# A change to a kernel

A Trainium2 kernel in Tile. Each change is traced through the code before it is run; then its result is given, and at the end why.

## The inputs

From the reference program:

~~~python
D_MODEL = 1024
BATCH = 1
SEQ = 512
DEPTH = 1
CHUNK = 64
MAX_STREAM_CHUNKS = 64
POOL_WINDOWS = (2, 4, 8, 16)
POOL_GROUPS = len(POOL_WINDOWS)
D_POOL = D_MODEL // 2
POOL_GW = D_POOL // POOL_GROUPS
D_CONV = D_MODEL // 2
CONV_WIDTH = 31
N_HEADS = 8
QK_NOPE = 64
QK_ROPE = 32
V_HEAD = 64
Q_LORA = 384
KV_LORA = 256
ROPE_THETA = 10000.0
Q_BLOCK = 128
N_BRANCH = 3
OFF_CONV = D_POOL
OFF_Q = OFF_CONV + 2 * D_CONV
OFF_KV = OFF_Q + Q_LORA
OFF_KR = OFF_KV + KV_LORA
OFF_GATE = OFF_KR + QK_ROPE
D_IN = OFF_GATE + N_BRANCH * D_MODEL
IN_SPLITS = (OFF_CONV, OFF_Q, OFF_KV, OFF_KR, OFF_GATE)
N_EXPERTS = 16
N_GROUPS = 4
EXPERTS_PER_GROUP = N_EXPERTS // N_GROUPS
TOPK_GROUPS = 1
TOP_K = 2
D_EXPERT = 512
MOE_BLOCK = 128
D_PLE = 256
DEEPNORM_ALPHA = (2 * DEPTH) ** 0.25
DEEPNORM_BETA = (8 * DEPTH) ** -0.25
LN_EPS = 1e-5
RMS_EPS = 1e-6
kernel_name = 'hybrid_pool_conv_mla_moe_deepnorm'
~~~

The reference program's inputs, by name, type and shape:

~~~text
x: float32 [1, 512, 1024]
p: float32 [1, 1, 512, 256]
positions: int32 [1, 512]
ln_in_g: float32 [1024]
ln_in_b: float32 [1024]
w_in: float32 [1, 1024, 5280]
b_gate: float32 [1, 3, 1024]
pool_w: float32 [1, 4, 128, 128]
pool_scale: float32 [1, 512]
pool_proj: float32 [1, 512, 1024]
conv_dw: float32 [1, 31, 512]
conv_b: float32 [1, 512]
conv_ln_g: float32 [1, 512]
conv_ln_b: float32 [1, 512]
conv_proj: float32 [1, 512, 1024]
q_norm_g: float32 [1, 384]
w_uq: float32 [1, 384, 768]
kv_norm_g: float32 [1, 256]
w_ukv: float32 [1, 256, 1024]
mla_proj: float32 [1, 512, 1024]
w_out: float32 [1, 1024, 1024]
ln1_g: float32 [1, 1024]
ln1_b: float32 [1, 1024]
w_router: float32 [1024, 16]
router_bias: float32 [16]
exp_w_up: float32 [1, 16, 1024, 1024]
exp_w_down: float32 [1, 16, 512, 1024]
ple_proj: float32 [1, 256, 1024]
ple_gate: float32 [1, 1024, 1024]
ln2_g: float32 [1, 1024]
ln2_b: float32 [1, 1024]
~~~

## The kernel

This version passes the check below. Parts that the changes do not touch are left out, as marked.

~~~python
import itertools
import math
from collections import deque
from contextlib import ExitStack
import concourse.bass as bass
import concourse.tile as tile
from concourse import mybir
from concourse._compat import with_exitstack
from concourse.masks import make_identity
F32 = mybir.dt.float32
F32R = mybir.dt.float32r
BF = mybir.dt.bfloat16
I32 = mybir.dt.int32
AF = mybir.ActivationFunctionType
OP = mybir.AluOpType
AX = mybir.AxisListType
PSUM = bass.MemoryType.PSUM
DRAM = bass.MemoryType.DRAM
P = 128
T = 512
D = 1024
KD = D // P
NT = T // P
NH = 8
E = 16
F = 512
CW = 31
ALPHA = 2.0 ** 0.25
LN_EPS = 1e-5
RMS_EPS = 1e-6
OFF_CONV = 512
OFF_Q = 1536
OFF_GATE = 2208
D_IN = 5280
PLO = (0, 240, 502, 764, 1024)
SCALE = 96 ** -0.5
NEG = -1e30
NU = 13
NV = 10
NR = 8
NS = 6
# ... lines 42 to 44 left out
LA = 3
LE = 15
GB_AT = 11
PLE_AT = (4, 9)
def sl(i, n=P):
    return slice(i * n, (i + 1) * n)
@with_exitstack
def trunk_kernel(ctx: ExitStack, tc: tile.TileContext, a, out, dbg=None):
    nc = tc.nc
    dbg = dbg or {}
    def pool(stack, name, side="left", **kw):
        return stack.enter_context(tc.tile_pool(name=name, bufs=1, side=side, reuse_waits="tile", **kw))
    const = pool(ctx, "const")
    small = pool(ctx, "small")
    ring = pool(ctx, "ring")
    psum = pool(ctx, "psum", space=PSUM)
    dram = pool(ctx, "dram", space=DRAM)
    mix, mrg, late, late2 = ExitStack(), ExitStack(), ExitStack(), ExitStack()
    pers = pool(ctx, "pers")
    gen = pool(mix, "gen")
    right = pool(mrg, "right", side="right")
    h_d = dram.tile([T, D], F32, name="h_d")
    h1_d = dram.tile([T, D], F32, name="h1_d")
    mg_d = dram.tile([D, T], F32, name="mg_d")
    th_d = dram.tile([D, T], F32, name="th_d")
    acc_d = dram.tile([T + P, D], F32, name="acc_d")
    def unit(name, shape, dt=F32R):
        return gen.tile([P] + list(shape), dt, name=name, tag="u", bufs=NU)
    def punit(name, shape, dt=F32R):
        return pers.tile([P] + list(shape), dt, name=name, tag="v", bufs=NV)
    def runit(name, shape, dt=F32R):
        return right.tile([P] + list(shape), dt, name=name, tag="r", bufs=NR)
    def wide(name, n=T, dt=F32):
        return gen.tile([P, n], dt, name=name, tag="s", bufs=NS)
    def keep2k(name, n=T, dt=F32):
        return gen.tile([P, n], dt, name=name, tag="zc", bufs=6)
    def tiny(name, n, bufs=3, dt=F32):
        return small.tile([P, n], dt, name=name, bufs=bufs)
    def acc(name):
        return psum.tile([P, 512], F32, name=name, tag="acc", bufs=4)
    def trp(name, dt=F32):
        return psum.tile([P, 512], dt, name=name, tag="tr", bufs=2)
    def rows(v, i0, n):
        return bass.AP(tensor=v.tensor, offset=v.offset + i0 * P, ap=[[P, n], [1, P]])
    def bcast(v, off, n):
        return bass.AP(tensor=v.tensor, offset=v.offset + off, ap=[[0, P], [1, n]])
    def tok(v, tt, n, w):
        return bass.AP(tensor=v.tensor, offset=v.offset + tt * P * w, ap=[[w, P], [1, n]])
    def wsrc(v, off, ld, nk, ncol):
        return bass.AP(tensor=v.tensor, offset=v.offset + off, ap=[[ld, P], [P * ld, nk], [1, ncol]])
    def split(raw, hi, lo, scale=None):
        if scale is None:
            nc.scalar.activation(hi, raw, AF.Copy)
            nc.vector.tensor_tensor(out=lo, in0=raw, in1=hi.bitcast(F32), op=OP.subtract)
        else:
            nc.scalar.activation(hi, raw, AF.Copy, scale=scale)
            nc.vector.scalar_tensor_tensor(out=lo, in0=raw, scalar=scale, in1=hi.bitcast(F32),
                                           op0=OP.mult, op1=OP.subtract)
    def mm3(o, lhs, rhs, first, last):
        nc.tensor.matmul(o, lhs[0], rhs[0], start=first, stop=False)
        nc.tensor.matmul(o, lhs[0], rhs[1], start=False, stop=False)
        nc.tensor.matmul(o, lhs[1], rhs[0], start=False, stop=last)
    ALL = slice(None)
    def pair(hl, *idx):
        return hl[0][idx], hl[1][idx]
    chunks = []
    ready = {}
    def want(key, name, off, ld, nk, ncol, alloc=None, gains=None):
        chunks.append((key, name, off, ld, nk, ncol, alloc, gains))
# ... lines 114 to 116 left out
    def raw_tile(key, shape):
        return gen.tile([P] + shape, F32, name="raw", tag="raw", bufs=3)
    def next_hl(nk, ncol):
        return [ring.tile([P, nk, ncol], F32R, name=n, tag=n, bufs=3) for n in ("whi", "wlo")]
    def emit_raw(i=None, alloc=None):
        i = len(raws) if i is None else i
        key, name, off, ld, nk, ncol = chunks[i][:6]
        pad = E if key[:2] == ("pg", 0) else 0
        raw = (alloc or raw_tile)(i, [nk, pad + ncol])
        if pad:
            nc.sync.dma_start(raw[:, :, :E], wsrc(a["w_router"], key[2] * 4 * P * E, E, nk, E))
        nc.sync.dma_start(raw[:, :, pad:], wsrc(a[name], off, ld, nk, ncol))
        raws[i] = raw
# ... lines 130 to 144 left out
    def take(key, ahead=2):
        i = next(i for i, c in enumerate(chunks) if c[0] == key)
        while emitted[0] < min(i + 1 + ahead, half_chunks):
            emit_chunk()
        while len(raws) < min(i + 4, half_chunks):
            emit_raw()
        return ready.pop(key)
    def junk(n):
        return gen.tile([P, D], BF, name="jk", tag="fa", bufs=1)[:, :n]
    def layer_stats(x, n):
        s1 = tiny("s1", 1)
        jk = junk(n)
        nc.scalar.activation(jk, x, AF.Copy, accum_out=s1)
# ... lines 158 to 160 left out
        jk = junk(n)
        nc.scalar.activation(jk, x, AF.Square, bias=nm, accum_out=s2)
# ... lines 163 to 167 left out
    def layer_norm(x, g, b, parts=1):
        nm, rs = layer_stats(x, D)
        w = D // parts
        nc.vector.scalar_tensor_tensor(out=x[:, :w], in0=x[:, :w], scalar=nm, in1=g[:, :w], op0=OP.add, op1=OP.mult)
        for i in range(parts):
            c = sl(i, w)
            if i:
                nc.vector.scalar_tensor_tensor(out=x[:, c], in0=x[:, c], scalar=nm, in1=g[:, c],
                                               op0=OP.add, op1=OP.mult)
            nc.vector.scalar_tensor_tensor(out=x[:, c], in0=x[:, c], scalar=rs, in1=b[:, c],
                                           op0=OP.mult, op1=OP.add)
    def load_gb(g, b, alloc):
        r = []
        for n, v in (("lng", g), ("lnb", b)):
            t = alloc(n, [D], F32)
            nc.sync.dma_start(t, bcast(v, 0, D))
            r.append(t)
        return r
    def dump(name, tt, src):
        if name in dbg:
            nc.gpsimd.dma_start(dbg[name][sl(tt), :], src)
    xt = []
    def load_x(tt):
        x = punit("xt", [D], F32)
        nc.sync.dma_start(x, tok(a["x"], tt, D, D))
        xt.append(x)
    load_x(0)
    gb_in = load_gb(a["ln_in_g"], a["ln_in_b"], punit)
    for tt in range(1, NT):
        load_x(tt)
    ident = const.tile([P, P], F32, name="ident")
    make_identity(nc, ident)
    mhalf = const.tile([P, 8], F32, name="mhalf")
    nc.vector.memset(mhalf, -0.5)
    warm = small.tile([P, 1], F32, name="warm", bufs=1)
# ... lines 203 to 214 left out
    def want_qkv(hf):
        want(("uq", hf, 0), "w_uq", 384 * hf, 768, 2, 384, gains=[("q_norm_g", 0), ("q_norm_g", 1)])
        want(("uq", hf, 1), "w_uq", 384 * hf + 2 * P * 768, 768, 1, 384, gains=[("q_norm_g", 2)])
        want(("ukv", hf), "w_ukv", 512 * hf, D, 2, 512, gains=[("kv_norm_g", 0), ("kv_norm_g", 1)])
    def want_gates(br, proj):
        for m in range(KD):
            want(("gl", br, m), "w_in", OFF_GATE + br * D + P * m, D_IN, KD, P)
            if proj and m % 2 == 0:
                want(("pj", br, m // 2), proj, P * m, D, 4, 256)
# ... lines 224 to 235 left out
    def want_ple(q):
        n = PLO[q + 1] - PLO[q]
        for j in range(2):
            want(("pg", q, j), "ple_gate", PLO[q] + 4 * j * P * D, D, 4, n)
        want(("pp", q), "ple_proj", PLO[q], D, 2, n)
    def want_expert(part, e, n):
        nk = 4 if part == "xu" else 2
        for q in range(nk):
            want((part, e, n, q), {"xu": "exp_w_up", "xd": "exp_w_down"}[part],
                 e * 2 * nk * P * D + 2 * q * P * D + 512 * n, D, 2, 512)
    def want_down(e):
        for n in range(2):
            want_expert("xd", e, n)
# ... lines 249 to 261 left out
    def new_T(name, alloc):
        return [[alloc(f"{name}{s}{q}", [2, T]) for q in range(KD // 2)] for s in range(2)]
    def kT_of(hl, k, cols):
        return hl[0][k // 2][:, k % 2, cols], hl[1][k // 2][:, k % 2, cols]
    def transpose_split(src, tt, hl):
        for q in range(4):
            pp = trp("tp")
            for k in range(2):
                nc.tensor.transpose(pp[:, sl(k)], src[:, sl(2 * q + k)], ident)
            split(pp[:, :256].rearrange("p (k c) -> p k c", k=2), hl[0][q][:, :, sl(tt)], hl[1][q][:, :, sl(tt)])
    hT = new_T("hT", unit)
    for tt in range(NT):
# ... lines 274 to 277 left out
    def w_in_tile(o, w, cols=ALL):
        for k in range(KD):
            mm3(o[:, cols], pair(w, ALL, k, ALL), kT_of(hT, k, cols), k == 0, k == KD - 1)
# ... lines 281 to 289 left out
    vr = gen.tile([64, P], F32, name="vr", tag="s", bufs=NS)
# ... lines 291 to 298 left out
    dwr = gen.tile([32, 512], F32, name="dwr", tag="s", bufs=NS)
    nc.sync.dma_start(dwr[:CW, :], bass.AP(tensor=a["conv_dw"].tensor, offset=a["conv_dw"].offset,
                                              ap=[[512, CW], [1, 512]]))
    pos_i = gen.tile([P, NT], I32, name="pos_i", bufs=1)
    nc.sync.dma_start(pos_i, bass.AP(tensor=a["positions"].tensor, offset=a["positions"].offset,
                                       ap=[[1, P], [P, NT]]))
    vec = gen.tile([P, nvec], F32, name="vec", bufs=1)
# ... lines 306 to 308 left out
    vhalf = gen.tile([P, nvec], F32, name="vhalf", bufs=1)
    nc.vector.tensor_scalar(vhalf, vec, 0.5, None, op0=OP.mult)
    dw = gen.tile([P, 4, 32], F32, name="dw", bufs=1)
# ... lines 312 to 316 left out
    def vcol(name, i, half=False):
        c = vo[name] + i
        return (vhalf if half else vec)[:, c:c + 1]
    def conv_tile(key):
        if key in first:
            return first[key][0]
        ps = acc("c1")
        w_in_tile(ps, take(key))
        return ps
# ... lines 326 to 328 left out
        th = wide("th")
        nc.scalar.activation(th, pg, AF.Tanh, scale=0.5)
# ... lines 331 to 346 left out
    def tap(n):
        for _ in range(n):
            next(tap_it, None)
    def conv_norm():
        nrm = []
        for tt in range(NT):
# ... lines 353 to 374 left out
    def zero_acc(zr):
        nc.gpsimd.memset(zr, 0.0)
        for i in range(NT + 1):
            nc.gpsimd.dma_start(acc_d[sl(i), :].rearrange("p (n c) -> p n c", n=2),
                                zr[:, None, :].to_broadcast([P, 2, 512]))
    zero_acc(wide("zr"))
    posf = gen.tile([P, NT], F32, name="posf", bufs=1)
    nc.vector.tensor_copy(posf, pos_i)
    invf = gen.tile([P, 16], F32, name="invf", bufs=1)
    for j in range(16):
        nc.gpsimd.memset(invf[:, j:j + 1], float(10000.0 ** (-j / 16.0)))
    ang = gen.tile([P, NT, 16], F32, name="ang", bufs=1)
    for tt in range(NT):
        nc.vector.tensor_scalar(ang[:, tt, :], invf, posf[:, tt:tt + 1], None, op0=OP.mult)
    cs = gen.tile([P, 2, NT, 16], F32, name="cs", bufs=1)
# ... lines 390 to 393 left out
    for s, (turn, lag) in enumerate(((0.25, 0.5 * math.pi), (0.0, 0.0))):
        kk = gen.tile([P, NT, 16], F32, name="kk", bufs=2)
        nc.vector.tensor_scalar(kk, ang, 1.0 / (2.0 * math.pi), turn, op0=OP.mult, op1=OP.add)
        nc.vector.tensor_scalar(kk, kk, magic, magic, op0=OP.add, op1=OP.subtract)
        rr = gen.tile([P, NT, 16], F32, name="rr", bufs=2)
# ... lines 399 to 405 left out
    cos2 = gen.tile([P, NT, 2, 16], F32, name="cos2", bufs=1)
    sin2 = gen.tile([P, NT, 2, 16], F32, name="sin2", bufs=1)
# ... lines 408 to 411 left out
    def rope(o, x, tt, n):
        c = cos2[:, tt:tt + 1]
        s = sin2[:, tt:tt + 1]
        if n > 1:
            c = c.to_broadcast([P, n, 2, 16])
            s = s.to_broadcast([P, n, 2, 16])
        ta = gen.tile([P, n, 2, 16], F32, name="ropea", tag=f"ropea{n}", bufs=2)
        tb = gen.tile([P, n, 2, 16], F32, name="ropeb", tag=f"ropeb{n}", bufs=2)
        nc.vector.tensor_tensor(out=ta, in0=x, in1=c, op=OP.mult)
        nc.vector.tensor_tensor(out=tb, in0=x, in1=s, op=OP.mult)
        nc.vector.tensor_tensor(out=o[:, :, 0, :], in0=ta[:, :, 0, :], in1=tb[:, :, 1, :], op=OP.add)
        nc.vector.tensor_tensor(out=o[:, :, 1, :], in0=ta[:, :, 1, :], in1=tb[:, :, 0, :], op=OP.add)
    rcnt = gen.tile([P, 16], F32, name="rcnt", bufs=1)
# ... lines 425 to 430 left out
    krot = gen.tile([P, NT, 1, 2, 16], F32, name="krot", bufs=1)
# ... lines 432 to 452 left out
    def latents_T(tt, latq, latk):
        for k in range(5):
            pp = trp("tl")
            src = latq[:, sl(k)] if k < 3 else latk[:, sl(k - 3)]
            nc.tensor.transpose(pp[:, :P], src, ident)
            split(pp[:, :P], cT[k][:, 0, sl(tt)], cT[k][:, 1, sl(tt)])
    for tt in range(NT):
# ... lines 460 to 482 left out
    def pool_map(g):
        ps = acc("pg")
        mm3(ps, pair(pw, ALL, g, ALL), (mh[0][g // 2][:, g % 2, :], mh[1][g // 2][:, g % 2, :]), True, True)
        split(ps, pm[0][g // 2][:, g % 2, :], pm[1][g // 2][:, g % 2, :], vcol("pool_scale", g))
# ... lines 487 to 517 left out
        def heads_T(tt, qa, ka):
            for src, dst in ((qa, qT), (ka, kT)):
                for j in range(2):
                    pp = trp("tqk")
                    for h in range(2):
                        nc.tensor.transpose(pp[:96, sl(h)], src[:, 2 * j + h, :], ident)
                    split(pp[:96, :256].rearrange("p (h c) -> p h c", h=2), dst[j][0][:96, :, sl(tt)],
                          dst[j][1][:96, :, sl(tt)])
        for tt in range(NT):
# ... lines 527 to 530 left out
    def attend(t, h, qp):
# ... lines 532 to 536 left out
        if j == 0 and qp == 0:
            fas[h // 2] = gen.tile([P, T], F32, name="fa", tag="fa", bufs=1)
        fa = fas[h // 2]
        nk = 2 * qp + 2
        ph = [[gen.tile([P, 2, 256], F32R, name=f"pT{s}", tag="pt", bufs=5) for s in range(2)] for _ in range(qp + 1)]
        for s in range(2):
            nc.gpsimd.memset(ph[qp][s][:, 1, 0:P].bitcast(F32), 0.0)
        for qb in (2 * qp, 2 * qp + 1):
            n = P * (qb + 1)
            nn = max(n, 256)
            ps = psum.tile([P, 512], F32, name="sc", tag="sc", bufs=2)
# ... lines 548 to 567 left out
        po = psum.tile([P, 512], F32, name="po", tag="sc", bufs=2)
# ... lines 569 to 581 left out
    def gate(br, m):
        ps = acc("gl")
        w_in_tile(ps, take(("gl", br, m)))
        th = wide("th")
        nc.scalar.activation(th, ps, AF.Tanh, scale=0.5, bias=vcol("b_gate", br * KD + m, True))
        return th
    wp = {}
    def project(br, m, src, th, part):
        if m % 2 == 0:
            wp[br] = take(("pj", br, m // 2))
        py = acc("y")
        for k in range(4):
            mm3(py, pair(wp[br], ALL, k, sl(m % 2)), (src(0, k), src(1, k)), k == 0, k == 3)
        nc.vector.scalar_tensor_tensor(out=th, in0=th, scalar=1.0, in1=py, op0=OP.add, op1=OP.mult)
        if part:
            pt_ = wide("part")
            nc.gpsimd.dma_start(pt_, mg_d[sl(m), :])
            nc.vector.tensor_tensor(out=th, in0=th, in1=pt_, op=OP.add)
    t0 = qkv(0)
    pw = take(("pw",), 0)
    for g in range(4):
        pool_map(g)
    for m in range(KD):
        th = gate(0, m)
        project(0, m, lambda s, k: pm[s][k // 2][:, k % 2, :], th, False)
# ... lines 607 to 609 left out
    t1 = qkv(1)
    for m in range(KD):
        th = gate(1, m)
        nc.gpsimd.dma_start(th_d[sl(m), :], th)
        attend(t1, 4 + m // 2, m % 2)
        tap(5)
    for m in range(KD):
        th = gate(2, m)
        project(2, m, lambda s, k: att[k // 2][s][:, k % 2, :], th, True)
# ... lines 619 to 622 left out
    mT = new_T("mT", runit)
    for m in range(KD):
        th = wide("thc")
        nc.gpsimd.dma_start(th, th_d[sl(m), :])
        project(1, m, lambda s, k: cvh[s][k // 2][:, k % 2, :], th, True)
        hi, lo = kT_of(mT, m, ALL)
        nc.scalar.activation(hi, th, AF.Copy, scale=0.5)
# ... lines 630 to 634 left out
    resid = pool(ctx, "resid")
    moe = pool(ctx, "moe")
    lateA = pool(late, "lateA")
    def lunit(name, shape, dt=F32R):
        return lateA.tile([P] + list(shape), dt, name=name, bufs=1)
    def wide(name, n=T, dt=F32):
        return moe.tile([P, n], dt, name=name, tag="s", bufs=3)
    def junk(n):
        return moe.tile([P, D], BF, name="jk", tag="s", bufs=3)[:, :n]
    def rt(n, *s, dt=F32):
        return moe.tile([P] + list(s), dt, name=n, bufs=1)
    raw_slots = deque([[pers, "v", NV, -1] for _ in range(NV)] + [[moe, "mr2", NR2, -1] for _ in range(NR2)])
    hl_slots = deque([(ring, ("whi", "wlo"), 3)] * 3 + [(moe, ("xhi", "xlo"), NP2)] * NP2)
    held = {"gb": True, "pg": True}
    late_raws = {next(i for i, c in enumerate(chunks) if c[0] == ("xu", 0, 0, q)): t
                 for q, t in enumerate(("xe0", "xe1", "ae", "yb"))}
    def raw_free():
        i = raw_slots[0][3]
        return not held[i] if i in held else i < emitted[0]
    def raw_tile(owner, shape, dt=F32):
        slot = raw_slots[0]
        raw_slots.rotate(-1)
        slot[3] = owner
        return slot[0].tile([P] + shape, dt, name="raw", tag=slot[1], bufs=slot[2])
    def next_hl(nk, ncol):
        pl, tags, n = hl_slots[0]
        hl_slots.rotate(-1)
        return [pl.tile([P, nk, ncol], F32R, name=t, tag=t, bufs=n) for t in tags]
    def prefetch():
        while raw_free():
            i = next((i for i in range(emitted[0], len(chunks)) if i not in raws and i not in late_raws), None)
            if i is None:
                return
            emit_raw(i)
    def take(key, ahead=0):
        i = next(i for i, c in enumerate(chunks) if c[0] == key)
        advance(min(i + 1 + ahead, len(chunks)) - emitted[0])
        return ready.pop(key)
    def advance(n):
        for _ in range(n):
            emit_chunk()
            prefetch()
    def gather(si, xg):
        nc.gpsimd.indirect_dma_start(out=xg, out_offset=None, in_=h1_d[:, :],
                                     in_offset=bass.IndirectOffsetOnAxis(ap=si, axis=0),
                                     bounds_check=T - 1, oob_is_err=False)
        return xg
    first = emitted[0]
    while len(raws) < first + GB_AT:
        emit_raw()
    h1 = []
    for tt in range(NT):
        h1.append(resid.tile([P, D], F32, name=f"h1{tt}", bufs=1))
        nc.gpsimd.dma_start(h1[tt], h_d[sl(tt), :])
    gb1 = load_gb(a["ln1_g"], a["ln1_b"], lambda n, s_, dt: raw_tile("gb", s_))
    pg_hl = [raw_tile("pg", [4, PLO[1] + E], F32R) for _ in range(2)]
    pt = [wide(f"pt{j}").rearrange("p (t c) -> p t c", t=2) for j in range(2)]
    for j in range(2):
        nc.sync.dma_start(pt[j], bass.AP(tensor=a["p"].tensor, offset=a["p"].offset + j * 2 * P * 256,
                                         ap=[[256, P], [P * 256, 2], [1, 256]]))
    rbias = rt("rbias", E)
# ... lines 696 to 714 left out
    def w_out_tiles(n, q, tt, w):
        for k in range(2):
            mm3(ps[n, tt], kT_of(mT, 2 * q + k, sl(tt)), pair(w, ALL, k, ALL), q == 0 and k == 0, q == 3 and k == 1)
    s1 = rt("s1h", NT, 2)
    def w_out_done(n, tt):
        hr = h1[tt][:, sl(n, 512)]
        nc.vector.scalar_tensor_tensor(out=hr, in0=hr, scalar=ALPHA, in1=ps[n, tt], op0=OP.mult, op1=OP.add,
                                       accum_out=s1[:, tt, n:n + 1])
    for tt in range(NT):
        ps[0, tt] = acc("wo")
    for q in range(4):
        w = take(("wo", 0, q), LA)
        for tt in range(NT):
            w_out_tiles(0, q, tt, w)
        if q == 1:
            for k in range(2):
                pp = trp("pp")
                for tt in range(NT):
                    nc.tensor.transpose(pp[:, sl(tt)], pt[tt // 2][:, tt % 2, sl(k)], ident)
                nc.scalar.activation(pT[0][:, k, :], pp, AF.Copy, scale=0.5)
                nc.vector.scalar_tensor_tensor(out=pT[1][:, k, :], in0=pp, scalar=0.5, in1=pT[0][:, k, :].bitcast(F32),
                                               op0=OP.mult, op1=OP.subtract)
    for tt in range(NT):
# ... lines 738 to 740 left out
    def norm_sums(tt):
        w_out_done(1, tt)
        nm = tiny("nm", 1)
        nc.vector.tensor_scalar(nm, s1[:, tt, 0:1], s1[:, tt, 1:2], -1.0 / D, op0=OP.add, op1=OP.mult)
        return nm
    def norm_scale(tt, nm):
        s2 = tiny("s2", 1)
        nc.scalar.activation(junk(D), h1[tt], AF.Square, bias=nm, accum_out=s2)
        nc.vector.scalar_tensor_tensor(out=h1[tt], in0=h1[tt], scalar=nm, in1=gb1[0], op0=OP.add, op1=OP.mult)
        ve = tiny("ve", 1)
        nc.vector.tensor_scalar(ve, s2, 1.0 / D, LN_EPS, op0=OP.mult, op1=OP.add)
        rs = tiny("rs", 1)
        nc.gpsimd.tensor_tensor(out=rs, in0=ve, in1=mhalf[:, :1], op=OP.pow)
        return rs
    def norm_shift(tt, rs):
        nc.vector.scalar_tensor_tensor(out=h1[tt], in0=h1[tt], scalar=rs, in1=gb1[1], op0=OP.mult, op1=OP.add)
        nc.gpsimd.dma_start(h1_d[sl(tt), :], h1[tt])
        dump("h1", tt, h1[tt])
    def h1_T(tt):
        for q in range(2):
            pp = trp("tp")
            for k in range(4):
                nc.tensor.transpose(pp[:, sl(k)], h1[tt][:, sl(4 * q + k)], ident)
            split(pp.rearrange("p (k c) -> p k c", k=4), h1T[0][:, sl(q, 4), sl(tt)], h1T[1][:, sl(q, 4), sl(tt)])
    pw_ = {}
    pgs = {}
    def ple_gate(q, tt, k0=0, k1=KD):
        n = PLO[q + 1] - PLO[q] + (E if q == 0 else 0)
        if k0 == 0:
            pgs[q, tt] = acc("plg")[:, :n]
        for k in range(k0, k1):
            if ("pg", q, k // 4) not in pw_:
                pw_["pg", q, k // 4] = take(("pg", q, k // 4))
            mm3(pgs[q, tt], (h1T[0][:, k, sl(tt)], h1T[1][:, k, sl(tt)]), pair(pw_["pg", q, k // 4], ALL, k % 4, ALL),
                k == 0, k == KD - 1)
    def ple_mm(q, tt, k0=0):
        ple_gate(q, tt, k0)
        n = PLO[q + 1] - PLO[q]
        pg = pgs[q, tt]
        if q == 0:
            nc.scalar.activation(aff[:, tt, :], pg[:, :E], AF.Tanh, scale=0.5)
            pg = pg[:, E:]
        th = moe.tile([P, n], F32, name="eth", bufs=3)
        nc.scalar.activation(th, pg, AF.Tanh, scale=0.5)
        if ("pp", q) not in pw_:
            pw_["pp", q] = take(("pp", q))
        pe = psum.tile([P, 512], F32, name="pe", tag="sc", bufs=2)[:, :n]
        for k in range(2):
            mm3(pe, (pT[0][:, k, sl(tt)], pT[1][:, k, sl(tt)]), pair(pw_["pp", q], ALL, k, ALL), k == 0, k == 1)
        return q, tt, th, pe
    def ple_add(q, tt, th, pe):
        nc.vector.scalar_tensor_tensor(out=th, in0=th, scalar=1.0, in1=pe, op0=OP.add, op1=OP.mult)
        hr = h1[tt][:, PLO[q]:PLO[q + 1]]
        nc.vector.scalar_tensor_tensor(out=hr, in0=hr, scalar=ALPHA, in1=th, op0=OP.mult, op1=OP.add)
    def w_out_row(tt, qs):
        for q in qs:
            if q == 0:
                ps[1, tt] = psum.tile([P, 512], F32, name="wo", tag="sc", bufs=2)
            w_out_tiles(1, q, tt, w2[q])
    w_out_row(0, range(4))
    norm_shift(0, norm_scale(0, norm_sums(0)))
    w_out_row(1, range(4))
    sums = norm_sums(1)
    w_out_row(2, range(1))
    h1_T(0)
    norm_shift(1, norm_scale(1, sums))
    w_out_row(2, range(1, 4))
    w_out_row(3, range(1))
    sums = norm_sums(2)
    advance(1)
    h1_T(1)
    rs = norm_scale(2, sums)
    w_out_row(3, range(1, 4))
# ... lines 814 to 816 left out
    mrg.close()
    moer = pool(ctx, "moer", side="right")
    raw_slots.extendleft([[moer, "mr3", NR3, -1] for _ in range(NR3)])
    for i, t in late_raws.items():
        emit_raw(i, lambda i, shape: moer.tile([P] + shape, F32, name="raw", tag=t, bufs=1))
    advance(1)
    norm_shift(3, rs)
    held["gb"] = False
    prefetch()
    ple_gate(0, 0)
    h1_T(2)
    ple_gate(0, 1, 0, 4)
    e0 = ple_mm(0, 0, KD)
    h1_T(3)
    e1 = ple_mm(0, 1, 4)
    ple_add(*e0)
    advance(2)
    e2 = ple_mm(0, 2)
    ple_add(*e1)
    ple_gate(0, 3, 0, 4)
    held["pg"] = False
    advance(1)
    ple_add(*e2)
    e3 = ple_mm(0, 3, 4)
    nc.vector.tensor_scalar(aff, aff, 1.0, 0.5, op0=OP.add, op1=OP.mult)
    sel = rt("sel", NT, E)
    nc.vector.tensor_tensor(out=sel, in0=aff, in1=rbias[:, None, :].to_broadcast([P, NT, E]), op=OP.add)
    s4 = sel.rearrange("p t (g e) -> p (t g) e", e=4)
    pr6 = rt("pr6", NT * 4, 6)
    nc.vector.tensor_tensor(out=pr6[:, :, 0:3], in0=s4[:, :, 0:3], in1=s4[:, :, 1:4], op=OP.add)
# ... lines 847 to 850 left out
    def first_max(v, n, name, o=None):
        mx = rt(name + "m", NT)
        nc.vector.tensor_reduce(out=mx, in_=v, axis=AX.X, op=OP.max)
        if o is None:
            o = rt(name, NT, n)
        nc.vector.tensor_tensor(out=o, in0=v, in1=mx[:, :, None].to_broadcast([P, NT, n]), op=OP.is_equal)
        nc.vector.tensor_tensor(out=o, in0=o, in1=desc[:, None, :n].to_broadcast([P, NT, n]), op=OP.mult)
        nc.vector.tensor_reduce(out=mx, in_=o, axis=AX.X, op=OP.max)
        nc.vector.tensor_tensor(out=o, in0=desc[:, None, :n].to_broadcast([P, NT, n]),
                                in1=mx[:, :, None].to_broadcast([P, NT, n]), op=OP.is_equal)
        return o
    kept = first_max(gs, 4, "keep")
    selm = rt("selm", NT, E)
    sm4 = selm.rearrange("p t (g e) -> p (t g) e", e=4)
    def per_expert(v):
        return v.rearrange("p t g -> p (t g)")[:, :, None].to_broadcast([P, NT * 4, 4])
    nc.vector.tensor_tensor(out=sm4, in0=s4, in1=per_expert(kept), op=OP.mult)
    off = rt("off", NT, 4)
    nc.vector.tensor_scalar(off, kept, 1.0, 1e30, op0=OP.subtract, op1=OP.mult)
# ... lines 870 to 875 left out
    first_max(selm2, E, "oh1", oh[1])
    ohb = rt("ohb", NT, E, dt=BF)
    nc.vector.tensor_tensor(out=ohb, in0=oh[0], in1=oh[1], op=OP.add)
    f0 = ple_mm(1, 0)
    ple_gate(1, 1)
    pps = trp("pos")
    for tt in range(NT):
        o = pps[:, sl(tt, E)]
        for t2 in range(tt + 1):
            nc.tensor.matmul(o, tri if t2 == tt else ones, ohb[:, t2, :], start=t2 == 0, stop=t2 == tt)
    wts = rt("wts", NT, 2)
    wsum = rt("wsum", NT)
    pk_ = rt("pk", NT, 2)
    prod = [rt(f"prod{c}", NT, E) for c in range(2)]
    for c in range(2):
        nc.vector.tensor_tensor(out=prod[c], in0=aff, in1=oh[c], op=OP.mult)
    ple_add(*e3)
    for c in range(2):
        nc.vector.tensor_reduce(out=wts[:, :, c], in_=prod[c], axis=AX.X, op=OP.add)
    nc.vector.tensor_reduce(out=wsum, in_=wts, axis=AX.X, op=OP.add)
    for c in range(2):
        nc.vector.tensor_tensor(out=rv[c][:, :, 0, :], in0=oh[c], in1=tokid[:, :, None].to_broadcast([P, NT, E]),
                                op=OP.mult)
# ... lines 899 to 906 left out
    for c in range(2):
        nc.vector.tensor_tensor(out=rv[c][:, :, 1, :], in0=oh[c], in1=wts[:, :, c:c + 1].to_broadcast([P, NT, E]),
                                op=OP.mult)
        av = wide("av").rearrange("p (t s) -> p t s", t=NT)
        nc.vector.tensor_tensor(out=av, in0=slotf[:, None, :].to_broadcast([P, NT, P]),
                                in1=pk_[:, :, c:c + 1].to_broadcast([P, NT, P]), op=OP.is_equal)
        avs.append(av)
    f1 = ple_mm(1, 1, KD)
    ple_gate(1, 2, 0, 4)
    pslot = trp("slot")
    for c in range(2):
        for tt in range(NT):
            nc.tensor.matmul(pslot[:, :48], avs[c][:, tt, :], rv[c][:, tt].rearrange("p a e -> p (a e)"),
                             start=(c == 0 and tt == 0), stop=(c == 1 and tt == NT - 1))
    gidx = rt("gidx", E, dt=I32)
    nc.vector.tensor_scalar(gidx, pslot[:, :E], float(T), None, op0=OP.add)
    xg = moer.tile([P, D], F32, name="xg", bufs=1)
    nc.gpsimd.memset(xg, 0.0)
    gather(gidx[:, 0:1], xg)
    ple_add(*f0)
    f2 = ple_mm(1, 2, 4)
    ple_add(*f1)
    advance(2)
    sv = rt("sv", 3, E)
    nc.vector.tensor_copy(sv.rearrange("p a e -> p (a e)"), pslot[:, :48])
    sif = rt("sif", E)
    nc.vector.tensor_scalar(sif, sv[:, 2, :], -1.0, 1.0, op0=OP.mult, op1=OP.add)
    nc.vector.scalar_tensor_tensor(out=sif, in0=sif, scalar=trash, in1=sv[:, 0, :], op0=OP.mult, op1=OP.add)
    sidx = rt("sidx", E, dt=I32)
    nc.vector.tensor_scalar(sidx, sif, float(T), None, op0=OP.add)
    ple_add(*f2)
    ple_gate(1, 3, 0, 4)
    def flip(xg):
        xe = [moer.tile([P, KD, P], F32R, name=f"xe{s}", tag=f"xe{s}", bufs=1) for s in range(2)]
        for q in range(2):
            pp = trp("tx")
            for k in range(4):
                nc.tensor.transpose(pp[:, sl(k)], xg[:, sl(4 * q + k)], ident)
            split(pp.rearrange("p (k c) -> p k c", k=4), xe[0][:, sl(q, 4), :], xe[1][:, sl(q, 4), :])
        return xe
    def up_proj(xe, w_up, up, count):
        for _ in range(count):
            k, n, w = next(w_up)
            mm3(up[n], pair(xe, ALL, k, ALL), w, k == 0, k == KD - 1)
    def glu(up):
        s = wide("s")
        nc.scalar.activation(s, up[0], AF.Silu)
        nc.vector.tensor_tensor(out=s, in0=s, in1=up[1], op=OP.mult)
        return s
    def act_T(s, pl=None):
        pp = trp("ta")
        for k in range(4):
            nc.tensor.transpose(pp[:, sl(k)], s[:, sl(k)], ident)
        ae = (pl or moer).tile([P, 2, 4, P], F32R, name="ae", tag="ae", bufs=1)
        ae = [ae[:, s_] for s_ in range(2)]
        split(pp.rearrange("p (k c) -> p k c", k=4), ae[0], ae[1])
        return ae
    def down_proj(ae, w_dn):
        dn = [psum.tile([P, 512], F32, name="dn", tag="sc", bufs=2) for _ in range(2)]
        for k, n, w in w_dn:
            mm3(dn[n], pair(ae, ALL, k, ALL), w, k == 0, k == 3)
        return dn
    def scatter(dn, wt, si, pl=None):
        yb = (pl or moer).tile([P, D], F32, name="yb", tag="yb", bufs=1)
        for n in range(2):
            nc.scalar.activation(yb[:, sl(n, 512)], dn[n], AF.Copy, scale=wt)
        nc.gpsimd.indirect_dma_start(out=acc_d[:, :], out_offset=bass.IndirectOffsetOnAxis(ap=si, axis=0),
                                     in_=yb, in_offset=None, compute_op=OP.add)
    def stream(key, n, first, last, ahead=None):
        for q in range(first, last):
            w = take(key + (n, q), ahead)
            for k in range(2):
                yield 2 * q + k, n, pair(w, ALL, k, ALL)
    def row_stream(v, base, nk):
        for k in range(nk):
            raw = raw_tile(None, [2, 512])
            ix = small.tile([P, 1], I32, name="ix", bufs=4)
            nc.vector.tensor_scalar(ix, base, float(k * P), None, op0=OP.add)
            nc.gpsimd.indirect_dma_start(out=raw.rearrange("p n c -> p (n c)"), out_offset=None,
                                         in_=v.rearrange("l e k n -> (l e k) n"),
                                         in_offset=bass.IndirectOffsetOnAxis(ap=ix, axis=0))
            hl = next_hl(2, 512)
            split(raw, hl[0], hl[1])
            for n in range(2):
                yield k, n, pair(hl, ALL, n, ALL)
    def extra_block(i, cum, cume, eid, lane):
        def st(n, *s, dt=F32):
            return moe.tile([P] + list(s), dt, name=n, tag="x" + n, bufs=1)
# ... lines 995 to 1006 left out
        nc.vector.tensor_scalar(shift, er[:, 1:2], float(P), None, op0=OP.mult)
        pslot = trp("slot")
        for c in range(2):
            for tt in range(NT):
# ... lines 1011 to 1017 left out
                nc.vector.tensor_tensor(out=sp, in0=pk_[:, tt, c:c + 1], in1=shift, op=OP.subtract)
                av = wide("av")[:, :P]
                nc.vector.tensor_scalar(av, slotf, sp, None, op0=OP.is_equal)
                nc.tensor.matmul(pslot[:, :3], av, rv, start=(c == 0 and tt == 0), stop=(c == 1 and tt == NT - 1))
        sx = st("sx", 3)
        nc.vector.tensor_copy(sx, pslot[:, :3])
        sf = st("sf", 1)
        nc.vector.tensor_scalar(sf, sx[:, 2:3], -1.0, 1.0, op0=OP.mult, op1=OP.add)
        nc.vector.scalar_tensor_tensor(out=sf, in0=sf, scalar=trash, in1=sx[:, 0:1], op0=OP.mult, op1=OP.add)
        si = st("si", 1, dt=I32)
        nc.vector.tensor_scalar(si, sf, float(T), None, op0=OP.add)
        bu = st("bu", 1)
        nc.vector.tensor_scalar(bu, er[:, 0:1], float(D), lane, op0=OP.mult, op1=OP.add)
        bd = st("bd", 1)
        nc.vector.tensor_scalar(bd, er[:, 0:1], float(F), lane, op0=OP.mult, op1=OP.add)
        up = [acc("up") for _ in range(2)]
        xg = raw_tile(None, [D])
        nc.gpsimd.memset(xg, 0.0)
        up_proj(flip(gather(si, xg)), row_stream(a["exp_w_up"], bu, KD), up, 2 * KD)
        scatter(down_proj(act_T(glu(up)), row_stream(a["exp_w_down"], bd, 4)), sx[:, 1:2], si)
    def overflow():
        n_extra = nc.values_load(novi[0:1, 0:1], min_val=0, max_val=7)
        with tc.If(n_extra > 0):
            eid = rt("eid", E)
            nc.gpsimd.iota(eid, pattern=[[1, E]], base=0, channel_multiplier=0, allow_small_or_imprecise_dtypes=True)
            lane = rt("lane", 1)
            nc.gpsimd.iota(lane, pattern=[[0, 1]], base=0, channel_multiplier=1, allow_small_or_imprecise_dtypes=True)
            cume = rt("cume", E)
            nc.vector.tensor_copy(cume[:, 0:1], over[:, 0:1])
            for j in range(1, E):
                nc.vector.tensor_tensor(out=cume[:, j:j + 1], in0=cume[:, j - 1:j], in1=over[:, j:j + 1], op=OP.add)
            cum = rt("cum", E)
            nc.vector.tensor_tensor(out=cum, in0=cume, in1=over, op=OP.subtract)
            for i in range(7):
                extra_block(i, cum, cume, eid, lane)
    def final_loads():
        for tt in range(NT):
            nc.gpsimd.dma_start(h1[tt], acc_d[sl(tt), :], accum_op=OP.add)
    def up_part(e, n):
        if n == 0:
            ups[e] = [acc("up") for _ in range(2)]
        up_proj(xe, stream(("xu", e), n, 0, 4, LA if e < LE else 1), ups[e], KD)
    def down(ae, e, between=None):
        dn = [psum.tile([P, 512], F32, name="dn", tag="sc", bufs=2) for _ in range(2)]
        for n in range(2):
            for k, n, w in stream(("xd", e), n, 0, 2, LA if e < LE - 1 else 1):
                mm3(dn[n], pair(ae, ALL, k, ALL), w, k == 0, k == 3)
            if between and n == 0:
                between()
        if e + 1 < E:
            scatter(dn, sv[:, 1, e:e + 1], sidx[:, e:e + 1], lateB if e + 2 == E else None)
        return dn
    ups = {}
    xe = flip(xg)
    gather(gidx[:, 1:2], xg)
    ple_add(*ple_mm(1, 3, 4))
    up_part(0, 0)
    pcn = trp("cnt")
    for tt in range(NT):
        nc.tensor.matmul(pcn[:, :E], ones, ohb[:, tt, :], start=tt == 0, stop=tt == NT - 1)
    over = rt("over", E)
    nc.vector.tensor_scalar(over, pcn[:, :E], 128.0, None, op0=OP.is_gt)
# ... lines 1080 to 1082 left out
    nc.vector.tensor_reduce(out=nov, in_=over, axis=AX.X, op=OP.add)
    novi = rt("novi", 1, dt=I32)
    nc.vector.tensor_copy(novi, nov)
    up_part(0, 1)
    for e in range(E):
        s = glu(ups[e])
        if e + 1 < E:
            xe = flip(xg)
        if e + 2 < E:
            gather(gidx[:, e + 2:e + 3], xg)
        if 0 < e < E - 1:
            down(ae, e - 1)
        elif e == E - 1:
            last_ae = []
            down(ae, e - 1, lambda: last_ae.extend(act_T(s, lateB)))
        if e in PLE_AT:
            for tt in range(NT):
                ple_add(*ple_mm(2 + PLE_AT.index(e), tt))
                if tt == 0:
                    advance(2)
        if 0 < e < E - 1:
            ae = act_T(s)
        if e + 1 < E:
            up_part(e + 1, 0)
            if e == 0:
                ae = act_T(s)
            up_part(e + 1, 1)
        if e == PLE_AT[1]:
            late.close()
            lateB = pool(ctx, "lateB")
            toks = wide("toks")
            nc.gpsimd.iota(toks, pattern=[[1, T]], base=-T, channel_multiplier=0,
                           allow_small_or_imprecise_dtypes=True)
            last_hit = lateB.tile([P, T], F32R, name="last_hit", bufs=1)
            nc.vector.tensor_scalar(last_hit, toks, sv[:, 0, E - 1:E], None, op0=OP.is_equal)
    dn = down(last_ae, E - 1)
    gb2 = load_gb(a["ln2_g"], a["ln2_b"], lambda n, s_, dt: lateB.tile([P] + s_, dt, name=n, bufs=1))
    manual.close()
    wl = sv[:, 1, E - 1:E]
    yl = [lateB.tile([P, 2, 512], F32R, name=f"yl{s_}", bufs=1) for s_ in range(2)]
# ... lines 1123 to 1128 left out
    def final_psum(tt, n):
        if tt < 2:
            return acc("fin")
        if tt == 2:
            return trp("fin")
        return psum.tile([P, 512], F32, name="fin", tag="sc", bufs=2)
    def final_sum(tt):
        po = [final_psum(tt, n) for n in range(2)]
        s1 = tiny("s1h", 2)
        for n in range(2):
            for s_ in range(2):
                nc.tensor.matmul(po[n], last_hit[:, sl(tt)], yl[s_][:, n, :], start=s_ == 0, stop=tt == 0 and s_ == 1)
            if tt == 0:
                hr = h1[tt][:, sl(n, 512)]
                nc.vector.scalar_tensor_tensor(out=hr, in0=po[n], scalar=1.0, in1=hr, op0=OP.mult, op1=OP.add,
                                               accum_out=s1[:, n:n + 1])
                po[n] = hr
            else:
                nc.tensor.matmul(po[n], ident, h1[tt][:, sl(n, 512)], start=False, stop=True)
                nc.scalar.activation(junk(T), po[n], AF.Copy, accum_out=s1[:, n:n + 1])
        nm = tiny("nm", 1)
# ... lines 1150 to 1154 left out
    def final_scale(tt):
        po, nm, s2 = fst[tt]
        r = h1[tt]
        for n in range(2):
            nc.vector.scalar_tensor_tensor(out=r[:, sl(n, 512)], in0=po[n], scalar=nm, in1=gb2[0][:, sl(n, 512)],
                                           op0=OP.add, op1=OP.mult)
        ve = tiny("ve", 1)
        nc.vector.tensor_scalar(ve, s2[:, 0:1], s2[:, 1:2], 1.0 / D, op0=OP.add, op1=OP.mult)
        nc.vector.tensor_scalar(ve, ve, LN_EPS, None, op0=OP.add)
        rs = tiny("rs", 1)
        nc.gpsimd.tensor_tensor(out=rs, in0=ve, in1=mhalf[:, :1], op=OP.pow)
        return rs
    def final_store(tt, rs):
        for n in range(2):
            hr = h1[tt][:, sl(n, 512)]
            nc.vector.scalar_tensor_tensor(out=hr, in0=hr, scalar=rs, in1=gb2[1][:, sl(n, 512)],
                                           op0=OP.mult, op1=OP.add)
            nc.sync.dma_start(out[sl(tt), sl(n, 512)], hr)
    fst = [final_sum(0), final_sum(1)]
    frs = [final_scale(0)]
    for tt in range(1, NT):
# ... lines 1176 to 1180 left out
_INS = ['x', 'p', 'positions', 'ln_in_g', 'ln_in_b', 'w_in', 'b_gate', 'pool_w', 'pool_scale', 'pool_proj',
# ... lines 1182 to 1184 left out
def kernel(**inputs):
# ... lines 1186 to 1190 left out
    for name in _INS:
        v = np.ascontiguousarray(inputs[name])
        arrays[f"in_{name}_dram"] = v
        aps[name] = nc.dram_tensor(f"in_{name}_dram", v.shape, mybir.dt.from_np(v.dtype), kind="ExternalInput").ap()
    out = nc.dram_tensor("out_0_dram", (1, T, D), F32, kind="ExternalOutput").ap()
# ... lines 1196 to 1200 left out
~~~

## The check

Each version is built for the chip and then run in the instruction-level simulator with its race detector on. The run must end, and the outputs must be finite and agree with the reference within bounds. A version can fail by a data race, a semaphore race, a deadlock, NaN or inf, wrong values, a read of memory that it has not written, or a refusal by the build. The simulator fills memory that was never written with NaN and refuses most reads of bytes that still belong to an earlier tile. Tile gives a tile its slot at its first write; tiles of one tag take their slots in the order in which the code first writes them, while other ready work may be reordered; a deadlock over slots is found when the kernel is built.

## Change 1, to the kernel above

~~~diff
--- before.py
+++ after.py
@@ -638,9 +638,9 @@
     def lunit(name, shape, dt=F32R):
         return lateA.tile([P] + list(shape), dt, name=name, bufs=1)
     def wide(name, n=T, dt=F32):
-        return moe.tile([P, n], dt, name=name, tag="s", bufs=3)
+        return moe.tile([P, n], dt, name=name, tag="s", bufs=4)
     def junk(n):
-        return moe.tile([P, D], BF, name="jk", tag="s", bufs=3)[:, :n]
+        return moe.tile([P, D], BF, name="jk", tag="s", bufs=4)[:, :n]
     def rt(n, *s, dt=F32):
         return moe.tile([P] + list(s), dt, name=n, bufs=1)
     raw_slots = deque([[pers, "v", NV, -1] for _ in range(NV)] + [[moe, "mr2", NR2, -1] for _ in range(NR2)])
@@ -756,9 +756,9 @@
         nc.vector.scalar_tensor_tensor(out=h1[tt], in0=h1[tt], scalar=rs, in1=gb1[1], op0=OP.mult, op1=OP.add)
         nc.gpsimd.dma_start(h1_d[sl(tt), :], h1[tt])
         dump("h1", tt, h1[tt])
-    def h1_T(tt):
+    def h1_T(tt, bank=trp):
         for q in range(2):
-            pp = trp("tp")
+            pp = bank("tp")
             for k in range(4):
                 nc.tensor.transpose(pp[:, sl(k)], h1[tt][:, sl(4 * q + k)], ident)
             split(pp.rearrange("p (k c) -> p k c", k=4), h1T[0][:, sl(q, 4), sl(tt)], h1T[1][:, sl(q, 4), sl(tt)])
@@ -773,25 +773,33 @@
                 pw_["pg", q, k // 4] = take(("pg", q, k // 4))
             mm3(pgs[q, tt], (h1T[0][:, k, sl(tt)], h1T[1][:, k, sl(tt)]), pair(pw_["pg", q, k // 4], ALL, k % 4, ALL),
                 k == 0, k == KD - 1)
-    def ple_mm(q, tt, k0=0):
-        ple_gate(q, tt, k0)
-        n = PLO[q + 1] - PLO[q]
+    def ple_act(q, tt, th):
         pg = pgs[q, tt]
         if q == 0:
             nc.scalar.activation(aff[:, tt, :], pg[:, :E], AF.Tanh, scale=0.5)
             pg = pg[:, E:]
-        th = moe.tile([P, n], F32, name="eth", bufs=3)
         nc.scalar.activation(th, pg, AF.Tanh, scale=0.5)
+    def ple_proj(q, tt, pe):
         if ("pp", q) not in pw_:
             pw_["pp", q] = take(("pp", q))
-        pe = psum.tile([P, 512], F32, name="pe", tag="sc", bufs=2)[:, :n]
         for k in range(2):
             mm3(pe, (pT[0][:, k, sl(tt)], pT[1][:, k, sl(tt)]), pair(pw_["pp", q], ALL, k, ALL), k == 0, k == 1)
-        return q, tt, th, pe
-    def ple_add(q, tt, th, pe):
+    def ple_mm(q, tt, k0=0, bank=None):
+        ple_gate(q, tt, k0)
+        n = PLO[q + 1] - PLO[q]
+        th = moe.tile([P, n], F32, name="eth", bufs=3)
+        ple_act(q, tt, th)
+        pe = acc("pe") if q == 1 and tt < 2 else psum.tile([P, 512], F32, name="pe", tag="sc", bufs=2)
+        ple_proj(q, tt, pe[:, :n])
+        return q, tt, th, pe[:, :n]
+    def ple_mul(th, pe):
         nc.vector.scalar_tensor_tensor(out=th, in0=th, scalar=1.0, in1=pe, op0=OP.add, op1=OP.mult)
+    def ple_sum(q, tt, th):
         hr = h1[tt][:, PLO[q]:PLO[q + 1]]
         nc.vector.scalar_tensor_tensor(out=hr, in0=hr, scalar=ALPHA, in1=th, op0=OP.mult, op1=OP.add)
+    def ple_add(q, tt, th, pe):
+        ple_mul(th, pe)
+        ple_sum(q, tt, th)
     def w_out_row(tt, qs):
         for q in qs:
             if q == 0:
@@ -823,21 +831,20 @@
     norm_shift(3, rs)
     held["gb"] = False
     prefetch()
+    th0 = [wide("th0").rearrange("p (t c) -> p t c", t=2)[:, :, :PLO[1]] for _ in range(2)]
     ple_gate(0, 0)
-    h1_T(2)
+    ple_act(0, 0, th0[0][:, 0])
+    h1_T(2, acc)
     ple_gate(0, 1, 0, 4)
-    e0 = ple_mm(0, 0, KD)
     h1_T(3)
-    e1 = ple_mm(0, 1, 4)
-    ple_add(*e0)
+    ple_gate(0, 1, 4)
+    ple_act(0, 1, th0[0][:, 1])
     advance(2)
-    e2 = ple_mm(0, 2)
-    ple_add(*e1)
-    ple_gate(0, 3, 0, 4)
+    ple_gate(0, 2)
+    ple_act(0, 2, th0[1][:, 0])
+    ple_gate(0, 3)
+    ple_act(0, 3, th0[1][:, 1])
     held["pg"] = False
-    advance(1)
-    ple_add(*e2)
-    e3 = ple_mm(0, 3, 4)
     nc.vector.tensor_scalar(aff, aff, 1.0, 0.5, op0=OP.add, op1=OP.mult)
     sel = rt("sel", NT, E)
     nc.vector.tensor_tensor(out=sel, in0=aff, in1=rbias[:, None, :].to_broadcast([P, NT, E]), op=OP.add)
@@ -860,6 +867,13 @@
                                 in1=mx[:, :, None].to_broadcast([P, NT, n]), op=OP.is_equal)
         return o
     kept = first_max(gs, 4, "keep")
+    advance(1)
+    pe0 = []
+    for j in range(2):
+        pe = psum.tile([P, 512], F32, name="pe0", tag="sc", bufs=2)
+        pe0.append(pe.rearrange("p (t c) -> p t c", t=2)[:, :, :256][:, :, :PLO[1]])
+        for t2 in range(2):
+            ple_proj(0, 2 * j + t2, pe0[j][:, t2])
     selm = rt("selm", NT, E)
     sm4 = selm.rearrange("p t (g e) -> p (t g) e", e=4)
     def per_expert(v):
@@ -889,7 +903,6 @@
     prod = [rt(f"prod{c}", NT, E) for c in range(2)]
     for c in range(2):
         nc.vector.tensor_tensor(out=prod[c], in0=aff, in1=oh[c], op=OP.mult)
-    ple_add(*e3)
     for c in range(2):
         nc.vector.tensor_reduce(out=wts[:, :, c], in_=prod[c], axis=AX.X, op=OP.add)
     nc.vector.tensor_reduce(out=wsum, in_=wts, axis=AX.X, op=OP.add)
@@ -911,6 +924,8 @@
         nc.vector.tensor_tensor(out=av, in0=slotf[:, None, :].to_broadcast([P, NT, P]),
                                 in1=pk_[:, :, c:c + 1].to_broadcast([P, NT, P]), op=OP.is_equal)
         avs.append(av)
+    for j in range(2):
+        ple_mul(th0[j], pe0[j])
     f1 = ple_mm(1, 1, KD)
     ple_gate(1, 2, 0, 4)
     pslot = trp("slot")
@@ -926,7 +941,9 @@
     ple_add(*f0)
     f2 = ple_mm(1, 2, 4)
     ple_add(*f1)
-    advance(2)
+    advance(1)
+    for tt in range(NT):
+        ple_sum(0, tt, th0[tt // 2][:, tt % 2])
     sv = rt("sv", 3, E)
     nc.vector.tensor_copy(sv.rearrange("p a e -> p (a e)"), pslot[:, :48])
     sif = rt("sif", E)
@@ -936,14 +953,12 @@
     nc.vector.tensor_scalar(sidx, sif, float(T), None, op0=OP.add)
     ple_add(*f2)
     ple_gate(1, 3, 0, 4)
-    def flip(xg):
-        xe = [moer.tile([P, KD, P], F32R, name=f"xe{s}", tag=f"xe{s}", bufs=1) for s in range(2)]
-        for q in range(2):
-            pp = trp("tx")
-            for k in range(4):
-                nc.tensor.transpose(pp[:, sl(k)], xg[:, sl(4 * q + k)], ident)
-            split(pp.rearrange("p (k c) -> p k c", k=4), xe[0][:, sl(q, 4), :], xe[1][:, sl(q, 4), :])
-        return xe
+    advance(1)
+    def flip(xg, q):
+        pp = trp("tx")
+        for k in range(4):
+            nc.tensor.transpose(pp[:, sl(k)], xg[:, sl(4 * q + k)], ident)
+        split(pp.rearrange("p (k c) -> p k c", k=4), xe[0][:, sl(q, 4), :], xe[1][:, sl(q, 4), :])
     def up_proj(xe, w_up, up, count):
         for _ in range(count):
             k, n, w = next(w_up)
@@ -1033,7 +1048,10 @@
         up = [acc("up") for _ in range(2)]
         xg = raw_tile(None, [D])
         nc.gpsimd.memset(xg, 0.0)
-        up_proj(flip(gather(si, xg)), row_stream(a["exp_w_up"], bu, KD), up, 2 * KD)
+        gather(si, xg)
+        for q in range(2):
+            flip(xg, q)
+        up_proj(xe, row_stream(a["exp_w_up"], bu, KD), up, 2 * KD)
         scatter(down_proj(act_T(glu(up)), row_stream(a["exp_w_down"], bd, 4)), sx[:, 1:2], si)
     def overflow():
         n_extra = nc.values_load(novi[0:1, 0:1], min_val=0, max_val=7)
@@ -1056,7 +1074,12 @@
     def up_part(e, n):
         if n == 0:
             ups[e] = [acc("up") for _ in range(2)]
-        up_proj(xe, stream(("xu", e), n, 0, 4, LA if e < LE else 1), ups[e], KD)
+        for q in range(2):
+            up_proj(xe, stream(("xu", e), n, 2 * q, 2 * q + 2, LA if e < LE else 1), ups[e], 4)
+            if n == 1 and e + 1 < E:
+                flip(xg, q)
+        if n == 1 and e + 2 < E:
+            gather(gidx[:, e + 2:e + 3], xg)
     def down(ae, e, between=None):
         dn = [psum.tile([P, 512], F32, name="dn", tag="sc", bufs=2) for _ in range(2)]
         for n in range(2):
@@ -1068,7 +1091,9 @@
             scatter(dn, sv[:, 1, e:e + 1], sidx[:, e:e + 1], lateB if e + 2 == E else None)
         return dn
     ups = {}
-    xe = flip(xg)
+    xe = [moer.tile([P, KD, P], F32R, name=f"xe{s_}", tag=f"xe{s_}", bufs=1) for s_ in range(2)]
+    for q in range(2):
+        flip(xg, q)
     gather(gidx[:, 1:2], xg)
     ple_add(*ple_mm(1, 3, 4))
     up_part(0, 0)
@@ -1086,10 +1111,6 @@
     up_part(0, 1)
     for e in range(E):
         s = glu(ups[e])
-        if e + 1 < E:
-            xe = flip(xg)
-        if e + 2 < E:
-            gather(gidx[:, e + 2:e + 3], xg)
         if 0 < e < E - 1:
             down(ae, e - 1)
         elif e == E - 1:
@@ -1099,7 +1120,7 @@
             for tt in range(NT):
                 ple_add(*ple_mm(2 + PLE_AT.index(e), tt))
                 if tt == 0:
-                    advance(2)
+                    advance(1)
         if 0 < e < E - 1:
             ae = act_T(s)
         if e + 1 < E:
~~~

### Trace

1. The hunks in order.
 - `wide` and `junk` in `moe`: tag "s" goes from 3 to 4 buffers, 2 KiB each.
 - `h1_T` gains `bank=trp`, so its PSUM tag may be "tr" or "acc".
 - `ple_mm` and `ple_add` are split: `ple_act` and `ple_proj` come out of the first, `ple_mul` and `ple_sum` out of the second. `pe` for q=1, tt<2 moves from "sc" to "acc".
 - Quarter 0 of the PLE: `th0` is two "s" tiles viewed [P,2,240], replacing four "eth" tiles. `h1_T(2, acc)` is called, and `advance(1)` moves.
 - After `kept`: `pe0` is two "sc" banks, each with two column halves.
 - `ple_add(*e3)` is removed. `ple_mul` comes after the `avs` loop, and the four `ple_sum` calls come after `ple_add(*f1)`.
 - `flip(xg, q)` writes half of one long-lived `xe` pair, and `extra_block` uses that pair.
 - `up_part` calls `flip` and `gather` inside its n=1 pass. The loop's own `flip` and `gather` go.
 - The PLE loop's `advance(2)` becomes `advance(1)`.

2. Tag "s". Each tile is 512 fp32 or 1024 bf16, so 2048 bytes. The change adds one buffer, 2 KiB per partition in `moe`. The constants NR2, NP2 and NR3 are in lines left out, so the total cannot be formed. The pressure is as follows: `th0[0]` is first written at `ple_act(0, 0, ...)`, `th0[1]` at `ple_act(0, 2, ...)`, then the two `av` tiles. That makes four live, for four slots. Could a fifth holder close a cycle? `th0` is freed by `ple_sum`, whose operands come from `ple_mul`, `pe0` and `h1`, and which is written after both `av` tiles and before `glu(ups[0])`. The `avs` are freed by the `pslot` matmuls, which need no "s" slot. `glu(ups[0])` comes after both, so no cycle forms.

3. Shapes of `th0`. `p (t c)` with t=2 gives c=256, cut to 240 = PLO[1]. `pgs[0,tt]` has 240+16=256 columns, and `pg[:, E:]` leaves 240, which matches `th0[0][:, 0]`. The four writes cover (0,0), (0,1), (1,0), (1,1). `ple_mul(th0[j], pe0[j])` reads [P,2,240] on both operands, so columns 240 to 255 of each half are never read. Every byte read has a writer.

4. `pe0` banks. Each "sc" tile is one 2 KiB bank, with halves at fp32 columns 0 and 256. `ple_proj(0, 2*j + t2, pe0[j][:, t2])` runs k=0 with start, then k=1 with stop, for t2=0, then the same for t2=1. Does the second start harm the first half? The Trainium skill's PSUM page says a `first_mm` clears the written bits of the whole bank, not its data, and that PE matmuls land in program order. If the group for t2=0 is complete before the second start, its sums stand. The two groups write one bank, and Tile leaves TensorE pairs in queue order. Swapping whole groups would do no harm; the danger would be interleaving. The code emits the six matmuls of a group consecutively, and with that queue order no later group starts inside an earlier one. The suspicion closes on that.

5. Who needs "sc" while both `pe0` banks are held? The span runs from after `kept` to `ple_mul`. Inside it lies `f0 = ple_mm(1, 0)`, whose `pe` is `acc("pe") if q == 1 and tt < 2`, so it needs no "sc". `f1` also uses acc. `f2` (tt=2) takes "sc", after `ple_mul` in code. `ple_mul` reads `th0` and `pe0` only. No wait runs backwards.

6. Tag "acc", 4 banks, in first-write order: plg00, the two `h1_T(2, acc)` tiles, plg01, plg02, plg03, plg10, pe10, plg11, pe11, plg12, plg13, ups0 (two).
 - First trip: plg00 + 2 + plg01 = 4. plg02 waits for plg00, freed by `ple_act(0, 0)`, an earlier line.
 - Middle: at `ple_gate(1, 2, 0, 4)` the live tiles are pe10, pe11, plg12, with plg11 freed by the activation inside `f1`. That is three, or four before that activation.
 - Last: plg13 and two `ups`, after `ple_add(*f0)` and `ple_add(*f1)` free pe10 and pe11.
 
 `ple_add(*f0)` depends on its own `th` and `pe`. This closes.

7. Accumulation over `ple_gate`. `ple_gate(0, 1, 0, 4)` starts at k=0; `ple_gate(0, 1, 4)` has k0=4, allocates nothing, and stops at k=7. `ple_gate(1, 1)` then `ple_mm(1, 1, KD)` runs an empty range, then the activation. All four `ple_act(0, tt)` write `aff[:, tt, :]` before `tensor_scalar(aff, aff, ...)`. `h1_T(2)` precedes gate (0,2), and `h1_T(3)` precedes gate (0,3). All operands are written first.

8. `ple_sum` placement. It scales h1 columns 0 to 239 by ALPHA once per row. Its last reader before the scaling is `h1_T`, long done in code. `ple_add` for q=1 touches columns 240 to 501. No column is scaled twice, and `ple_add(*e3)` is covered by `ple_sum(0, 3, ...)`.

9. Emission counts. `late_raws` puts the raws for ("xu",0,0,0..3) in the "xe0", "xe1", "ae", "yb" slots, so `xe` needs the first two emitted. Take the chunks as pg, pg, pp for q=0, then for q=1, then xu (order partly left out). Before: take to 3, +2, +1 = 6, takes reach 6, +2 = 8. After: take to 2, +2 = 4, +1 = 5, pp already in, takes reach 6, +1 +1 = 8. With more emitted at the start both versions add 6 counting the first `advance(1)`. The two raws are consumed before `flip` either way. The later `advance(1)` in the PLE loop only defers, since `take` advances as far as its own key.

10. Weights held longer. `pp` of quarter 0 stays in its hl slot until the `pe0` matmuls. A later chunk that wants that slot waits for matmuls needing `pT`, `pp` and an "sc" bank, none of which depends on the later chunk. `held["pg"] = False` still follows the last gate of quarter 0.

11. `flip` inside `up_part`, e=0, n=1. q=0: the stream covers chunks 0 and 1, two yields each, so count 4 and k=0..3. Then `flip(xg, 0)` writes `xe[:, 0:4]` for expert 1. q=1: k=4..7, then `flip(xg, 1)` writes `xe[:, 4:8]`. Is any overwritten half read later for e=0? `up_part(0, 0)` precedes, and n=1 reads each half before its flip; Tile orders the overlap. Start is at k=0 and stop at k=7, once for each n.

12. The `xg` sequence. The initial flip reads expert 0, then `gather(gidx[:, 1:2])`. `up_part(0,1)` flips expert 1 and gathers 2. `up_part(7,1)` flips 8 and gathers 9. `up_part(14,1)` flips 15, with no gather as 16 is not below E. `up_part(15,1)` does neither. Every `up_part(e,0)` sees expert e.

13. `extra_block` now writes the shared `xe` through `flip(xg, q)` with its own local `xg` passed as an argument. The call to `overflow` is left out. `novi` is set after `up_part(0, 0)` and before `up_part(0, 1)`. A call at the tail would meet an `xe` no longer needed, and both halves are written before `up_proj(xe, ...)`. The printed lines do not show the call any earlier.

14. Operand legality: `ple_mul` has one PSUM input and one SBUF input on VectorE; the transposes to "acc" are fp32, 512 columns, one bank; `ple_act` reads PSUM on ScalarE. "eth" still has three buffers for f0, f1, f2.

15. Forecast. No cycle, stale read or miscount was found. The riskiest access is the early overwrite of `xe` in `up_part`, closed by `flip(xg, q)` following the last reads of that half. Residual risk is the 2 KiB of `moe` and the unseen call of `overflow`. The version is expected to pass.

Verdict before the run: it passes the check (chance of passing: 79 in 100).

### Result

The version passed the check.

## Why change 1 passed

A near version deadlocked:

~~~text
DeadlockException: Deadlock detected!
Tile raw_5260 (needed by I-5261, InstDMACopy from kernel.py::128) is waiting for a slot of tag 'v' of pool 'pers' (bufs=10); all of that tag's slots are held by raw_4415, raw_4421, raw_4451, raw_4495, raw_4525, raw_4559, raw_4563, raw_4695, raw_4952, raw_4954.
Tile xe1_5195 (needed by I-5202, InstTensorTensor from kernel.py::98) is waiting for a slot of tag 'xe1' (without tag= or offset=, a tile's tag is its name) of pool 'moer' (bufs=1); all of that tag's slots are held by raw_4756.
[cut]
~~~

From that version to this one:

~~~diff
--- before.py
+++ after.py
@@ -954,4 +954,5 @@
     ple_add(*f2)
     ple_gate(1, 3, 0, 4)
+    advance(1)
     def flip(xg, q):
         pp = trp("tx")
~~~

The most fragile place is the handover of the slots "xe0" and "xe1". `late_raws` puts the raws of ("xu", 0, 0, 0) and ("xu", 0, 0, 1) there, with `bufs=1`. `flip` writes its `xe` tiles to the same tags, so both chunks must have been emitted, their raws read, before the first `flip`.

From the `advance(1)` after the late raws to that `flip`, the old code advances 1 + 2 + 1 + 2 = 6 chunks; the new code 1 + 2 + 1 + 1 + 1 = 6. The near version lacks the last `advance(1)`, after `ple_gate(1, 3, 0, 4)`, and reaches 5. Its message fits one missing chunk: `xe1_5195` waits for tag 'xe1', held by `raw_4756`, likely the late raw of ("xu", 0, 0, 1). The next emission comes only after `flip`, from `take` in `up_part(0, 0)`.

The rule comes from the message and the stated check: a slot is given at first write, in code order within a tag, and the writer waits while all of that tag's slots are still held. `raw_5260` waiting behind ten raws in tag 'v' fits a stalled raw stream. The rest of the cycle is cut off; likely the late raw's split, which comes after `flip` in the code, is queued behind `flip`'s waiting write.

On a chip. No chip run of this version is shown, and a pass in the simulator leaves that open.

The trace in hindsight. The forecast was right. Step 9 decided it: it tied the late raws to the "xe0" and "xe1" slots and found equal totals, 8 and 8, with "both versions add 6" from the `advance(1)` after the late raws. Recounted, 1+2+1+2 and 1+2+1+1+1 agree. Dropping the final `advance(1)` turns its 8 into 7, which leaves exactly the second late raw, as the near version's 'xe1' line shows. Step 15 ranked the `xe` overwrite in `up_part` as riskiest; the near run shows the handover of step 9 breaking. Step 9 rested on a chunk order partly left out, step 13 on the unseen call of `overflow`. The pass settles the doubts over `moe` space and that call for the tested inputs.

To carry over. When a change moves or splits prefetch steps under a manual schedule, in a kernel that parks raw weights in another tile's single-buffer slot, count the chunks emitted before that tile's first write and check that the raw parked in its slot is among them.
